# A change to a kernel

A Trainium2 kernel in Tile. Each change is traced through the code before it is run; then its result is given, and at the end why.

## The inputs

From the reference program:

~~~python
D_MODEL = 2048
BATCH = 1
SEQ = 256
DEPTH = 1
N_MIXERS = 2
N_META = 16
CONV_WIDTH = 31
HEAD_DIM = 64
N_HEADS = D_MODEL // HEAD_DIM
N_KV_HEADS = N_HEADS // 8
GROUP = N_HEADS // N_KV_HEADS
WINDOW = 128
BLOCK = 128
N_BUCKETS = 32
MAX_DISTANCE = 128
D_FF = ((8 * D_MODEL + 3 * 256 - 1) // (3 * 256)) * 256
QKV_WIDTH = (N_HEADS + 2 * N_KV_HEADS) * HEAD_DIM
RMS_EPS = 1e-6
LN_EPS = 1e-5
NEG_INF = -1e30
CHUNK = 64
FOX_HEADS = 8
FOX_HEAD_DIM = 128
FOX_WIDTH = FOX_HEADS * FOX_HEAD_DIM
Q_BLOCK = 128
FORGET_BIAS_INIT = 3.0
POOL_WINDOWS = (2, 4, 8, 16)
POOL_GROUPS = len(POOL_WINDOWS)
POOL_WIDTH = 1024
POOL_GROUP_DIM = POOL_WIDTH // POOL_GROUPS
N_BRANCHES = 2
IN_SPLITS = (
    FOX_WIDTH,
    2 * FOX_WIDTH,
    3 * FOX_WIDTH,
    3 * FOX_WIDTH + FOX_HEADS,
    3 * FOX_WIDTH + FOX_HEADS + POOL_WIDTH,
)
IN_COLS = 3 * FOX_WIDTH + FOX_HEADS + POOL_WIDTH + N_BRANCHES * D_MODEL
PEER_HEADS = 8
PEER_KEYS = 128
PEER_EXPERTS = PEER_KEYS * PEER_KEYS
def setup_inputs(seed=0):
    out = dict(first_inputs(seed))
    for name, value in second_inputs(seed + 1).items():
        if name != "x":
            out[name + "_2"] = value
    return out
def setup_inputs(seed=0):
    import zlib
    import numpy as np
    out = dict(_drawn_inputs(seed))
    spreads = {}
    factors = {'norm_ffn_post': 3.568,
     'norm1_g_2': 5.072,
     'q_norm_g_2': 8.0,
     'k_norm_g_2': 22.011,
     'pool_scale_2': 17.574,
     'norm2_g_2': 30.344}
    for name, (base, spread) in spreads.items():
        noise = np.random.default_rng([zlib.crc32(name.encode()), seed]).standard_normal(out[name].shape)
        drawn = base * np.exp(spread * noise) if base else spread * noise
        out[name] = jnp.asarray(drawn.astype(out[name].dtype))
    for name, factor in factors.items():
        out[name] = (out[name] * factor).astype(out[name].dtype)
    return out
~~~

## The kernel

This version passes the check below. Parts that the changes do not touch are left out, as marked.

~~~python
import numpy as np
from contextlib import ExitStack
import concourse.bass as bass
from concourse import mybir
F32 = mybir.dt.float32
F32R = mybir.dt.float32r
U32 = mybir.dt.uint32
AF = mybir.ActivationFunctionType
ALU = mybir.AluOpType
P = 128
D = 2048
KD = 16
T = 256
TM = 272
FSPL = 4
FM = 11
NB = 3
UB, UW = 8, 1024
# ... lines 19 to 24 stand in the diff
NPE = {15: 16}
NA, NB2 = 3, 2
MDMA = 11
KM = 4
# ... lines 29 to 43 stand in the diff
class Weights:
    def __init__(self, K, srcs):
        self.K, self.srcs = K, srcs
        self.loaded = self.done = 0
        self.gate = ()
        self.raw, self.hl = {}, {}
    def load_to(self, n, step=UW):
        while self.loaded <= min(n, len(self.srcs) - 1):
# ... lines 52 to 58 stand in the diff
        self.load_to(i)
        self.hl[i] = self.K.whl.tile([P, 2, UW], F32R, tag="hl", name=f"wh{i}")
        self.K.nc.scalar.activation(self.hl[i][:, 0], self.raw[i], AF.Copy)
    def split_to(self, n, prio=PRIO):
        nc = self.K.nc
        while self.done <= min(n, len(self.srcs) - 1):
            i = self.done
            self.load_to(i)
            if self.srcs[i][1]:
                r = self.raw[i]
                with self.K.tc.high_priority(offset=prio), ExitStack() as ctx:
                    for g in self.gate:
                        ctx.enter_context(self.K.tc.issue_after(g.ins))
# ... lines 72 to 78 stand in the diff
    def H(self, i, o, n=P):
        return self.hl[i][:, 0, o:o + n]
    def L(self, i, o, n=P):
        return self.hl[i][:, 1, o:o + n]
class Kern:
    def __init__(self, ctx, tc, A, out):
        self.tc, self.nc, self.A, self.out = tc, tc.nc, A, out
        pool = lambda name, bufs, **k: ctx.enter_context(tc.tile_pool(name=name, bufs=bufs, **k))
        self.pool = pool
        self.cst = pool("cst", 1)
        self.wraw = pool("wraw", NRAW)
        self.whl = pool("whl", NHL)
        self.tmp = pool("tmp", 3)
        self.small = pool("small", 2)
        self.psA = pool("psA", 5, space=bass.MemoryType.PSUM)
        self.psB = pool("psB", 3, space=bass.MemoryType.PSUM)
# ... lines 95 to 104 stand in the diff
        self.hooks = []
        self.held = None
# ... lines 107 to 119 stand in the diff
        self.hooks.append([n, f])
    def run_hooks(self, n=1):
        for x in self.hooks:
            x[0] -= n
        due = [x for x in self.hooks if x[0] <= 0]
        self.hooks = [x for x in self.hooks if x[0] > 0]
        for x in due:
            with self.tc.issue_after(self.mm.ins):
                x[1]()
    def flush_hooks(self):
# ... lines 130 to 138 stand in the diff
    def f_block(self, ps, t, o, x, first, last, turn=False, n=T):
        w = [(2 * n, self.W.H(t, o)), (n, self.W.L(t, o))]
        for i, (c, b) in enumerate(w[::-1] if turn else w):
            self.mm = self.nc.tensor.matmul(ps[:, :c], b, x[:, :c], start=first and i == 0, stop=last and i == 1)
        self.run_hooks()
    def s_block(self, ps, t, o, x, first, last, one, n=T):
        nc = self.nc
        nc.tensor.matmul(ps[:, :n], self.W.H(t, o), x[:, :n], start=first, stop=False)
        nc.tensor.matmul(ps[:, :n], self.W.L(t, o), x[:, :n], start=False, stop=False)
        self.mm = self.end = nc.tensor.matmul(ps[:, :n] if one else ps[:, n:2 * n], self.W.H(t, o), x[:, n:2 * n],
                                              start=False, stop=last)
        self.run_hooks()
    def join(self, out, ps, n=T, m=P):
        nc = self.nc
        t = self.tmp.tile([P, T], F32, tag="join", name=self.nm("join"))
        nc.scalar.activation(t[:m], ps[:m, n:2 * n], AF.Copy)
        nc.vector.tensor_tensor(out=out, in0=ps[:m, :n], in1=t[:m], op=ALU.add)
    def split(self, hl, x):
        nc = self.nc
        n = x.shape[-1]
        nc.scalar.activation(hl[:, :n], x, AF.Copy)
        nc.vector.tensor_tensor(out=hl[:, n:2 * n], in0=x, in1=hl[:, :n].bitcast(F32), op=ALU.subtract)
    def root(self, r, v, a, x, scale=1.0, bias=0.0):
# ... lines 162 to 174 left out
    def warm(self, ins, n):
        nc = self.nc
        with self.tc.issue_after(ins.ins) if ins else ExitStack():
            ps = self.psB.tile([P, 512], F32, tag="b", name=self.nm("warm"))
            for _ in range(n):
                mm = nc.tensor.matmul(ps[:, :P], self.ones, self.ones, start=True, stop=True)
        return mm
    def rms(self, r, ps, v=None):
        t = lambda: self.tmp.tile([P, 2 * TM], F32, tag="sq", name=self.nm("v"), bufs=2)[:, :r.shape[-1]]
        self.root(r, t() if v is None else v, t(), ps, 1.0 / D, 1e-6)
    def start_rms(self):
        nc = self.nc
        t = lambda: self.tmp.tile([P, 2 * TM], F32, tag="sq", name=self.nm("v"), bufs=2)[:, :T]
        r, a, ss = t(), t(), self.ss[:, :T]
        nc.scalar.activation(r, ss, AF.Abs_reciprocal_sqrt, scale=1.0 / D)
# ... lines 190 to 195 left out
    def sumsq(self, m, x, bias=0.0):
# ... lines 197 to 202 left out
        if m == KD - 1:
            with self.tc.issue_after(self.end.ins):
                self.ss = self.psB.tile([P, 512], F32, tag="b", name=self.nm("ss"))
# ... lines 206 to 218 left out
    def consts(self):
        nc, A = self.nc, self.A
# ... lines 221 to 223 left out
        self.ident = c.tile([P, P], F32, name="ident")
        self.iota = c.tile([P, P], F32, name="iota")
# ... lines 226 to 234 left out
    def stream(self):
        A = self.A
        s = []
        self.first = {}
        def put(a, hl=True):
            u = len(s)
            for c in range(0, 2048, UW):
                s.append((a[:, c:c + UW], hl))
            return u
        def add(name, aps, hl=lambda i: True, head=False):
# ... lines 245 to 267 left out
            self.gl_tile[m] = put(A["gl"][m])
# ... lines 269 to 271 left out
                    self.gl_tile[j] = put(A["gl"][j])
# ... lines 273 to 277 left out
        self.W = Weights(self, s)
    def w_in_split(self, i):
        return i in W_IN_SPLIT
    def conv_stage(self):
        nc, A, W = self.nc, self.A, self.W
        with ExitStack() as ctx:
# ... lines 284 to 286 left out
            hg = self.xp.tile([P, KD, TM], F32, tag="X", name="hg")
# ... lines 288 to 339 left out
            t0 = self.first["w_in"]
# ... lines 341 to 431 left out
            for i in range(16):
# ... lines 433 to 435 left out
                pg = product(2 * i + 1)
# ... lines 437 to 442 left out
                    t = self.xp.tile([P, 8192], F32, tag="X", name="work")
# ... lines 444 to 458 left out
            with self.tc.issue_after(x.ins), self.tc.issue_after(y.ins):
                mm = diagonal_taps(15)
# ... lines 461 to 476 left out
            def scale(k, w):
# ... lines 478 to 480 left out
            def silu_of(j):
                nc.scalar.activation(conv[:, j], conv[:, j], AF.Silu, bias=self.col("ln_b")[:, j:j + 1],
                                     scale=self.col("ln_g")[:, j:j + 1])
# ... lines 484 to 525 left out
    def gemm_f(self, name, nm, x, evac, kd=KD, first=False, last=False, mid=None):
        W = self.W
        t0 = self.first[name]
        m = 0
        xk = (lambda k: x[k // 12][:, k % 12]) if isinstance(x, list) else (lambda k: x[:, k])
        def ev(m, ps):
            if self.held is None:
                evac(m, ps)
            else:
                self.held.append(lambda: evac(m, ps))
# ... lines 536 to 577 left out
    def post(self, y, h, gpre, nhl):
        nc = self.nc
        rb = self.r2
        def scale(k, w):
# ... lines 582 to 591 left out
        with self.tc.high_priority(offset=3 * PRIO), self.tc.manual_schedule(engines=ORDERED):
            it = self.start_rms()
# ... lines 594 to 616 left out
        return self.xp.tile([P, KD, 2 * cols], F32R, tag="X", name=name)
    def run(self):
        nc, tc = self.nc, self.tc
        self.consts()
        self.stream()
        self.sq = self.cst.tile([P, T], F32, name="sq")
        self.r2 = self.cst.tile([P, T], F32, name="r2")
        silu = self.conv_stage()
        with ExitStack() as late:
            big = self.big = late.enter_context(tc.tile_pool(name="big", bufs=1, reuse_waits="tile"))
            self.ex = late.enter_context(tc.tile_pool(name="ex", bufs=1, reuse_waits="tile"))
            self.t2 = late.enter_context(tc.tile_pool(name="t2", bufs=2, reuse_waits="tile"))
            h = self.bp.tile([P, KD, T], F32, tag="B", name="h")
            nc.scalar.dma_start(h, self.A["hT"][:, :, TM - T:])
            y = big.tile([P, KD, T], F32, tag="C", name="y")
            self.ffn_stage(h, y, silu)
            mg, hd = self.mix_stage(self.n, h)
            h = big.tile([P, KD, T], F32, tag="C", name="h3")
            nc.scalar.dma_start(h, hd)
            xn, acc = self.out_stage(mg, h)
            self.drain()
# ... lines 638 to 646 stand in the diff
            self.expert_out(xn, acc)
    def row_scale(self, h, dst, wait, hold, v=None):
        nc, tc = self.nc, self.tc
        w = self.big.tile([P, 4, 2, T], F32, tag="A2", name=self.nm("sqs"))
        s = w[:, 0]
        nc.scalar.activation(s, h[:, :2], AF.Square)
        for k in range(2, KD, 2):
            t = w[:, 1 + k // 2 % 3]
            nc.scalar.activation(t, h[:, k:k + 2], AF.Square)
            with tc.issue_after(self.after[1].ins):
# ... lines 657 to 660 left out
        def sums():
            ps = self.psB.tile([P, 512], F32, tag="b", name=self.nm("ss"))
# ... lines 663 to 667 left out
        self.hook(wait, sums)
    def ffn_stage(self, h, y, silu):
        nc, big, r2 = self.nc, self.big, self.r2
        def ev_out(gpost, bias):
            def f(m, ps):
                if m == KD - 1:
                    b, g = self.col(bias)[:, m:m + 1], self.col(gpost)[:, m:m + 1]
                    self.sumsq(m, ps[:, :T], b)
                    nc.vector.tensor_scalar(y[:, m], ps[:, :T], b, g, op0=ALU.add, op1=ALU.mult)
                    return
                t = self.tmp.tile([P, T], F32, tag="join", name=self.nm("join"))
                nc.scalar.activation(t, ps[:, T:], AF.Identity, bias=self.col(bias)[:, m:m + 1])
                nc.vector.tensor_tensor(out=y[:, m], in0=ps[:, :T], in1=t, op=ALU.add)
                self.sumsq(m, y[:, m])
                nc.scalar.activation(y[:, m], y[:, m], AF.Copy, scale=self.col(gpost)[:, m:m + 1])
# ... lines 683 to 686 left out
        mid = big.tile([P, FM, 2 * T], F32R, tag="A", name="mid")
        st = {}
        def ev_gu(q):
            def f(m, ps):
                g = self.tmp.tile([P, T], F32, tag="gu", name=self.nm("gu"), bufs=4)
                self.join(g, ps)
                nc.vector.tensor_tensor(out=g, in0=g, in1=r2, op=ALU.mult)
                if m % 2 == 0:
                    nc.scalar.activation(g, g, AF.Silu)
                    st["g"] = g
                else:
                    nc.vector.tensor_tensor(out=g, in0=g, in1=st["g"], op=ALU.mult)
                    self.split(mid[:, m // 2], g)
            return f
        def ev_dn(q):
            def f(m, ps):
                if q == FSPL - 1 and m == KD - 1:
                    nc.vector.tensor_tensor(out=y[:, m], in0=ps[:, :T], in1=y[:, m], op=ALU.add)
                    self.sumsq(m, y[:, m])
                    nc.scalar.activation(y[:, m], y[:, m], AF.Copy, scale=self.col("ffn_post")[:, m:m + 1])
                    return
                t = self.tmp.tile([P, T], F32, tag="join", name=self.nm("join"))
                nc.scalar.activation(t, ps[:, T:], AF.Copy)
                if q == 0:
                    nc.vector.tensor_tensor(out=y[:, m], in0=ps[:, :T], in1=t, op=ALU.add)
                else:
                    nc.vector.tensor_tensor(out=t, in0=ps[:, :T], in1=t, op=ALU.add)
                    nc.vector.tensor_tensor(out=y[:, m], in0=y[:, m], in1=t, op=ALU.add)
                if q == FSPL - 1:
# ... lines 716 to 726 stand in the diff
            [P, T], F32, tag=tag, name=self.nm(tag), bufs=bufs)
        misc = self.col("misc")
        qkv = big.tile([P, 3, 8, T], F32, tag="A", name="qkv")
        ex = self.ex
        rc = ex.tile([P, 4, 16], F32, name="rc")
        nc.scalar.dma_start(rc, self.A["rc"])
        mask = ex.tile([P, 3 * P], F32, name="mask")
        nc.scalar.dma_start(mask, self.A["mask"])
        pbs = []
        for i in range(3):
            b = ex.tile([P, 16 + T], F32, name=f"pb{i}")
            nc.vector.memset(b[:, :16], 0.0)
            pbs.append(b)
# ... lines 740 to 756 left out
        raw = tmp("gu", 4)[:, :128].rearrange("p (k c) -> p k c", k=16)
# ... lines 758 to 765 left out
            def f(m, ps):
                dst = qkv[:, w, m]
                s = tmp("sqk", bufs=3)
                self.join(dst, ps)
                nc.scalar.activation(s, dst, AF.Square)
                nc.scalar.activation(dst, dst, AF.Copy, scale=gq[:, :1] if w == 0 else misc[:, 9:10])
                def sums():
                    if m == 0:
                        stat[w] = self.acc()
                    nc.tensor.matmul(stat[w][:8, :T], self.pick[:, 7 - m:15 - m], s, start=m == 0, stop=m == 7)
                    if m == 7:
                        finish[w]()
                self.hook(HS, sums)
# ... lines 779 to 786 left out
        def norm_q():
            r = inv_norm(0)
            def turn():
                ps = self.psB.tile([P, 512], F32, tag="b", name=self.nm("qt"))
                for c in range(2):
                    nc.tensor.transpose(ps[:, 8 * c:8 * c + 8], r[:, c * P:c * P + P], self.ident[:8, :8])
                lf["rq"] = ex.tile([P, 16], F32, name="rq")
                nc.scalar.activation(lf["rq"], ps[:, :16], AF.Copy)
# ... lines 795 to 803 left out
        def fetch(hd):
            cbs[hd] = self.t2.tile([P, 2, T], F32, tag="cb", name=self.nm("cb"), bufs=2)
# ... lines 806 to 815 left out
        def values():
            t0 = self.first["v"]
            for cc in range(2):
# ... lines 819 to 831 left out
                def ev(cc=cc, pss=pss):
                    for c in range(2):
                        nc.scalar.activation(v_tok[:, c, cc * 512:cc * 512 + 512], pss[c], AF.Copy,
                                             scale=r3c[:, c:c + 1])
# ... lines 836 to 838 left out
        def forget():
# ... lines 840 to 843 left out
            def ev():
# ... lines 845 to 864 left out
                cs = ex.tile([8, T], F32, name="csum2")
# ... lines 866 to 882 left out
        oh = {}
        def scores(hd, cb):
# ... lines 885 to 888 left out
            def soft():
# ... lines 890 to 896 left out
                st = self.small.tile([P, 4], F32, tag="sst", name=self.nm("sst"), bufs=3)
# ... lines 898 to 926 left out
        oh["o"] = big.tile([P, 8, 2 * T], F32R, tag="C", name="oT")
# ... lines 928 to 939 left out
        hd = self.dram.tile([P, KD, T], F32, name="hd")
# ... lines 941 to 945 left out
        gl = {}
        def ev_gl(m, ps):
            if m >= NGE:
                gl[m] = self.t2.tile([P, 3 * P], F32, tag="probT" if m % 2 else "prob", name=self.nm("gl"))[:, :T]
# ... lines 950 to 952 left out
        def mm_gl(m):
            t0 = self.gl_tile[m]
# ... lines 955 to 982 left out
        mg = [big.tile([P, 12, 2 * T], F32R, tag="A", name="mgA")]
        for m in range(16):
# ... lines 985 to 987 left out
            t0 = self.br_tile[m]
# ... lines 989 to 995 left out
            def ev_br(m=m, pss=pss):
# ... lines 997 to 1005 left out
                if m == 12:
                    mg.append(big.tile([P, 4, 2 * T], F32R, tag="A2", name="mgB"))
# ... lines 1008 to 1011 left out
    def out_stage(self, mg, h):
        nc = self.nc
        acc = self.bp.tile([P, 2, D], F32, tag="B", name="yacc")
        def ev(m, ps):
            if m < KD - 1:
                t = self.tmp.tile([P, T], F32, tag="join", name=self.nm("join"))
                self.join(t, ps)
            else:
                t = ps[:, :T]
            nc.vector.tensor_tensor(out=h[:, m], in0=h[:, m], in1=t, op=ALU.add)
            self.sumsq(m, h[:, m])
# ... lines 1023 to 1035 left out
        def scale(k, w):
# ... lines 1037 to 1039 left out
        with self.tc.high_priority(offset=3 * PRIO), self.tc.manual_schedule(engines=ORDERED):
            copy = [tr(0), tr(2)]
            it = self.start_rms()
# ... lines 1043 to 1069 left out
    def query_stage(self, xn):
        nc = self.nc
        pk = self.pq
        self.start_lists()
        keys = pk.tile([P, 16, P], F32, name="keys")
        nc.scalar.dma_start(keys, self.A["keys"])
        val = [pk.tile([P, 8, 2, 16], F32, name=f"val{c}") for c in range(2)]
        idx = [pk.tile([P, 8, 2, 16], U32, name=f"idx{c}") for c in range(2)]
# ... lines 1078 to 1080 left out
        self.sel = [self.pk.tile([P, 3, P], F32, name=f"sel{c}") for c in range(2)]
        NEG = -3.4e38
        def top16(v, i, s):
            t = self.tmp.tile([P, T], F32, tag="join", name=self.nm("tk"))[:, :s.shape[-1]]
            nc.vector.max(out=v[:, :8], in_=s)
            nc.vector.max_index(i[:, :8], v[:, :8], s)
            nc.vector.match_replace(out=t, in_to_replace=v[:, :8], in_values=s, imm_value=NEG)
            nc.vector.max(out=v[:, 8:], in_=t)
            nc.vector.max_index(i[:, 8:], v[:, 8:], t)
        def cand(hd, c):
            t = self.tmp.tile([P, T], F32, tag="gu", name=self.nm("cand"), bufs=4)
            nc.vector.tensor_tensor(out=t.rearrange("p (a b) -> p a b", a=16),
                                    in0=val[c][:, hd, 0].unsqueeze(2).to_broadcast([P, 16, 16]),
                                    in1=val[c][:, hd, 1].unsqueeze(1).to_broadcast([P, 16, 16]), op=ALU.add)
            top16(top[c][:, hd], pos[c][:, hd], t)
            if hd == 7:
                self.choose(c, val, idx, top, pos, idf)
        def ev(m, ps):
            hd, half = m // 2, m % 2
            q = self.tmp.tile([P, T], F32, tag="gu", name=self.nm("qT"), bufs=4)
            self.join(q, ps)
            def mm():
# ... lines 1103 to 1114 stand in the diff
        nc, pk = self.nc, self.pq
        U = lambda nm: pk.tile([P, P], U32, tag="ci", name=self.nm(nm), bufs=2)
        X = mybir.AxisListType.X
        def decode():
            nc.vector.tensor_copy(idf[c], idx[c])
            a, b = U("a"), U("b")
            p = pos[c].rearrange("p h s -> p (h s)")
            nc.vector.tensor_scalar(a, p, 4, None, op0=ALU.logical_shift_right)
            nc.vector.tensor_scalar(b, p, 15, None, op0=ALU.bitwise_and)
            ab = pk.tile([P, 2, P], F32, tag="ab", name=self.nm("ab"), bufs=2)
            nc.vector.tensor_copy(ab[:, 0], a)
# ... lines 1126 to 1133 stand in the diff
                out=t, in0=ab[:, w].rearrange("p (h s) -> p h s", h=8)[:, h0:h0 + 4].unsqueeze(3)
                .to_broadcast([P, 4, 16, 16]),
                in1=self.iota[:, :16].unsqueeze(1).unsqueeze(1).to_broadcast([P, 4, 16, 16]), op=ALU.is_equal)
            nc.vector.tensor_tensor(out=t, in0=t, in1=idf[c][:, h0:h0 + 4, w].unsqueeze(2).to_broadcast([P, 4, 16, 16]),
                                    op=ALU.mult)
            nc.vector.tensor_reduce(self.sel[c][:, w].rearrange("p (h s) -> p h s", h=8)[:, h0:h0 + 4], t, axis=X,
                                    op=ALU.add)
        def gates():
            g = self.sel[c][:, 2].rearrange("p (h s) -> p h s", h=8)
            nc.vector.tensor_tensor(out=g, in0=top[c], in1=top[c][:, :, 0:1].to_broadcast([P, 8, 16]), op=ALU.subtract)
            nc.scalar.activation(g, g, AF.Exp)
            def norm():
                s = pk.tile([P, 8], F32, tag="gsum", name=self.nm("gs"), bufs=2)
                nc.vector.tensor_reduce(s, g, axis=X, op=ALU.add)
# ... lines 1148 to 1221 stand in the diff
        self.eid = lp.tile([P, P], F32, name="eid")
        for x, a in ((self.tri, "tri"), (self.eid, "eid")):
            nc.scalar.dma_start(x, self.A[a])
# ... lines 1225 to 1238 stand in the diff
        b = w[:, 3072:3072 + 2 * NJ].rearrange("p (k j) -> p k j", k=2)
        nc.vector.tensor_scalar(b, self.used[:, :, ND:], 0.0, None, op0=ALU.is_gt)
        nc.vector.tensor_tensor(out=f[:, 1], in0=b[:, 0], in1=b[:, 1], op=ALU.mult)
        nc.vector.tensor_tensor(out=f[:, 0], in0=b[:, 0], in1=f[:, 1], op=ALU.subtract)
        nc.vector.tensor_tensor(out=f[:, 2], in0=b[:, 1], in1=f[:, 1], op=ALU.subtract)
        nc.vector.scalar_tensor_tensor(out=b[:, 1], in0=b[:, 0], scalar=-1.0, in1=f[:, 2], op0=ALU.mult,
                                       op1=ALU.subtract)
        nc.vector.tensor_scalar(f[:, 3], b[:, 1], 1.0, None, op0=ALU.add)
        for x in a:
            nc.vector.memset(x[:, :257], 0.0)
        def mm():
            x = w[:, :N]
            ps = [self.psB.tile([P, 512], F32, tag="b", name=self.nm("cls")) for _ in range(2)]
            nc.tensor.matmul(ps[0][:, :N], self.tri, x, start=True, stop=True)
            nc.tensor.matmul(ps[1][:, :N], self.ones, x, start=True, stop=True)
            nc.scalar.activation(r, ps[0][:, :N], AF.Copy)
            nc.scalar.activation(a[0][:, 257:], ps[1][:, :N - 1], AF.Copy)
            for i in range(9):
                scan(i)
            place()
# ... lines 1259 to 1262 left out
        def place():
# ... lines 1264 to 1268 left out
            nc.vector.scalar_tensor_tensor(out=self.more, in0=x[:1, 3 * NJ:3 * NJ + 1], scalar=P * E1 + 0.5,
                                           in1=y[:1, 1:2], op0=ALU.is_gt, op1=ALU.add)
            nc.vector.tensor_tensor(out=r, in0=r, in1=x, op=ALU.add)
            nc.vector.tensor_tensor(out=r, in0=r, in1=w[:, :N], op=ALU.mult)
            nc.vector.tensor_tensor(out=r[:, :2 * NJ], in0=r[:, :2 * NJ], in1=r[:, 2 * NJ:], op=ALU.add)
            nc.vector.tensor_tensor(out=r[:, :NJ], in0=r[:, :NJ], in1=r[:, NJ:2 * NJ], op=ALU.add)
            scatter()
        def scatter():
            U = lambda nm: self.pg.tile([P, NJ], U32, tag="ui", name=nm, bufs=3)
            n, q, k = U("n"), U("q"), U("k")
            v = b.rearrange("p k j -> p (k j)")
            nc.vector.tensor_copy(n, r[:, :NJ])
            nc.vector.tensor_scalar(q, n, 127, None, op0=ALU.bitwise_and)
            nc.vector.tensor_scalar(k, n, 7, None, op0=ALU.logical_shift_right)
            nc.vector.tensor_copy(v[:, :NJ], q)
            nc.vector.tensor_copy(v[:, NJ:], k)
# ... lines 1285 to 1314 stand in the diff
            self.gemm_f("U", U1, xn, ev_a)
            self.budget = 2.6
        else:
            self.gemm_f("U2", P - U1, xn, lambda j, ps: ev_a(j + U1, ps))
    def expert_out(self, xn, acc):
        nc, tc = self.nc, self.tc
        both = (0, 1)
        one = [(b, (0,), True) for b in range(S1)] + [(b, (1,), True) for b in range(E0, E1)]
        two = [(b, both, True) for b in range(S1, E0)]
        seq, k = [(j, both, False) for j in range(ND)], 0
        for i, x in enumerate(one):
            seq.append(x)
            m = (i + 1) * len(two) // len(one)
            seq += two[k:m]
            k = m
        rest = [(b, (0,), True) for b in range(E0, E1)] + [(b, both, True) for b in range(E1, NJ)] + \
# ... lines 1331 to 1346 stand in the diff
                b, cs, listed = x
# ... lines 1348 to 1356 stand in the diff
                    for o in range(0, D, UW):
                        h = self.whl.tile([P, 2, UW], F32R, tag="hl", name=self.nm("vh"))
                        nc.scalar.activation(h[:, 0], r[:, o:o + UW], AF.Copy)
                        z = nc.vector.tensor_tensor(out=h[:, 1], in0=r[:, o:o + UW], in1=h[:, 0].bitcast(F32),
                                                    op=ALU.subtract)
                        hl[x].append(h)
                return z
            def prepare_hidden(x):
                a, cs = ag.pop(x), slice(x[1][0], x[1][-1] + 1)
                m = vp.tile([P, 2, P], F32, tag="vm", name=self.nm("vm"), bufs=2)
                h = hid[x] = vp.tile([P, 2, 2, P], F32R, tag="hid", name=self.nm("hid"), bufs=3)
                with tc.high_priority(offset=PRIO):
                    nc.vector.tensor_tensor(out=m[:, cs], in0=a[:, cs, :P], in1=a[:, cs, P:], op=ALU.mult)
                    nc.scalar.activation(h[:, 0, cs], m[:, cs], AF.Copy)
                    nc.vector.tensor_tensor(out=h[:, 1, cs], in0=m[:, cs], in1=h[:, 0, cs].bitcast(F32),
                                            op=ALU.subtract)
# ... lines 1373 to 1376 left out
            def products(x, pss, first, last):
                for c in x[1]:
                    xh, xl = hid[x][:, 0, c], hid[x][:, 1, c]
                    for q in range(4):
                        w = hl[x][q // 2]
                        o = q % 2 * 512
                        ps = pss[c][q]
                        for i, (l, r) in enumerate(((xh, 0), (xh, 1), (xl, 0))):
                            nc.tensor.matmul(ps, l, w[:, r, o:o + 512], start=first[c] == x and i == 0,
                                             stop=last[c] == x and i == 2)
# ... lines 1387 to 1406 stand in the diff
                               for c in both]
# ... lines 1408 to 1414 stand in the diff
                pass
            v = nc.values_load(self.more, min_val=0, max_val=3)
            with tc.If(v > 0):
                for _ in run(rest):
                    pass
def build(tc, A, out):
    with ExitStack() as ctx:
        Kern(ctx, tc, A, out).run()
# ... lines 1423 to 1477 left out
def kernel(**inputs):
# ... lines 1479 to 1483 left out
    arrays, A = {}, {}
    for name, a in laid.items():
        arrays[f"in_{name}_dram"] = a
        A[name] = nc.dram_tensor(f"in_{name}_dram", a.shape, mybir.dt.from_np(a.dtype), kind="ExternalInput").ap()
# ... lines 1488 to 1492 left out
~~~

## The check

Each version is built for the chip and then run in the instruction-level simulator with its race detector on. The run must end, and the outputs must be finite and agree with the reference within bounds. A version can fail by a data race, a semaphore race, a deadlock, NaN or inf, wrong values, a read of memory that it has not written, or a refusal by the build. The simulator fills memory that was never written with NaN and refuses most reads of bytes that still belong to an earlier tile. Tile gives a tile its slot at its first write; tiles of one tag take their slots in the order in which the code first writes them, while other ready work may be reordered; a deadlock over slots is found when the kernel is built. The race detector takes semaphore waits and drains, with what follows from them, as order. Queue order serves between TensorE's matmuls and transposes, except in the row-tile case below; on another engine it does not order a compute instruction's write after an earlier compute instruction's read, whatever the distance. It also counts as data races, when nothing orders them, two engines on one PSUM bank and 32-partition quadrant, reads included; two matmuls from different row tiles of one tiling mode into one bank and quadrant; and two Pool instructions in which different Q7 cores both read or both write the same 16 partitions, the cores being counted from each operand's start partition. A wait on an engine's compute instruction covers its earlier compute instructions. Most reads of SBUF or PSUM bytes last written under another tensor's name are refused, padding included.

## Change 1, to the kernel above

~~~diff
--- before.py
+++ after.py
@@ -19,6 +19,7 @@
 NRAW, NHL, LOOK = 4, 7, 5
 NGE = 8
 PRIO, HPRIO = 700, 100
+DATA = mybir.DependencyInfo(mybir.DependencyClass.Sync, mybir.DependencyReason.DATA)
 ORDERED = {mybir.EngineType.DVE, mybir.EngineType.Activation}
 NUP, LAG = 4, 3
 NACT = [0, 0] + [8] * 13 + [0]
@@ -29,15 +30,13 @@
 SPE, SPL, SPM, HI, SPL2 = 65, 66, 67, 70, (68, 68, 68, 69, 70, 70, 70, 70)
 HG, HM, HS, HC2, HT, HV = 19, 38, 14, 6, 24, 8
 KS = 2
-CH, BU = 4, 3.8
+CH = 4
 U1 = 120
-ND = 4
+ND = 2
 NJ = 128 - ND
-S1, E0, E1 = 26, 79, 108
-NLS = 8
-GT = 32
-HG2, GP = 10, 32
+S1, E0, E1 = 27, 81, 110
 LV = 4, 3, 2, 2
+JF, JL, GP = ((37, 2), (67, 1.4)), 119, 16
 W_IN_SPLIT = range(4, 32, 2)
 COLS = ["mix_pre", "b_a", "b_g", "b_dw", "ln_g", "ln_b", "b_out", "mix_post",
         "ffn_pre", "ffn_post", "n1", "n2", "misc"]
@@ -52,7 +51,7 @@
             i = self.loaded
             r = self.K.wraw.tile([P, UW], F32, tag="raw", name=f"wr{i}")
             for o in range(0, UW, step):
-                self.K.nc.sync.dma_start(r[:, o:o + step], self.srcs[i][0][:, o:o + step])
+                self.last = self.K.nc.sync.dma_start(r[:, o:o + step], self.srcs[i][0][:, o:o + step])
             self.raw[i] = r
             self.loaded += 1
     def high(self, i):
@@ -72,7 +71,8 @@
                     if i not in self.hl:
                         self.high(i)
                     h = self.hl[i]
-                    nc.vector.tensor_tensor(out=h[:, 1], in0=r, in1=h[:, 0].bitcast(F32), op=ALU.subtract)
+                    self.split = nc.vector.tensor_tensor(out=h[:, 1], in0=r, in1=h[:, 0].bitcast(F32),
+                                                         op=ALU.subtract)
             self.done += 1
             if self.srcs[i][1]:
                 self.load_to(i + NRAW)
@@ -95,10 +95,13 @@
         self.dram = pool("dram", 1, space=bass.MemoryType.DRAM)
         self.xp = pool("xp", 1)
         self.bp = pool("bp", 1)
-        self.ag = self.dram.tile([2 * P * P, 2 * P], F32, name="ag")
-        self.agv = self.ag.rearrange("(c i j) t -> c i j t", c=2, i=P)
-        self.ls = [self.dram.tile([P * P, 1], F32, name=f"ls{k}") for k in range(NLS)]
-        self.side = []
+        self.ag = [self.dram.tile([P * P * 2 * P, 1], F32, name=f"ag{c}") for c in range(2)]
+        self.rows = [x.rearrange("(e t) o -> e (t o)", t=2 * P) for x in self.ag]
+        self.agv = [x.rearrange("(i j t) o -> i j (t o)", i=P, j=P) for x in self.ag]
+        self.ls = self.dram.tile([P * P, 1], F32, name="ls")
+        self.wrote = {}
+        self.plan = {}
+        self.side, self.late = [], []
         self.credit = 0
         self.budget = 2.6
         self.uid = 0
@@ -107,13 +110,15 @@
     def nm(self, s):
         self.uid += 1
         return f"{s}_{self.uid}"
-    def aside(self, cost, f):
-        self.side.append((cost, f))
+    def aside(self, cost, f, late=False):
+        (self.late if late else self.side).append((cost, f))
+    def next(self):
+        return (self.side or self.late).pop(0)
     def tick(self, t, prio=PRIO):
         self.W.split_to(t + LOOK, prio)
         self.credit = min(self.credit, 0) + self.budget
-        while self.side and self.credit > 0:
-            c, f = self.side.pop(0)
+        while (self.side or self.late) and self.credit > 0:
+            c, f = self.next()
             self.credit -= c
             f()
     def hook(self, n, f):
@@ -130,9 +135,9 @@
         while self.hooks:
             self.run_hooks(99)
     def drain(self):
-        while self.side or self.hooks:
-            while self.side:
-                self.side.pop(0)[1]()
+        while self.side or self.late or self.hooks:
+            while self.side or self.late:
+                self.next()[1]()
             self.flush_hooks()
     def acc(self):
         return self.psA.tile([P, 512], F32, tag="acc", name=self.nm("acc"))
@@ -638,9 +643,8 @@
         with ExitStack() as late:
             self.lp = late.enter_context(tc.tile_pool(name="lp", bufs=1, reuse_waits="tile"))
             with ExitStack() as ctx:
-                self.gctx, self.qctx = ctx, ExitStack()
-                self.pk = ctx.enter_context(tc.tile_pool(name="pk", bufs=1, reuse_waits="tile"))
-                self.pq = self.qctx.enter_context(tc.tile_pool(name="pq", bufs=1, reuse_waits="tile"))
+                self.pg = ctx.enter_context(tc.tile_pool(name="pg", bufs=1, reuse_waits="tile"))
+                self.pk = self.pq = ctx.enter_context(tc.tile_pool(name="pq", bufs=1, reuse_waits="tile"))
                 self.query_stage(xn)
                 self.expert_in(xn)
                 self.drain()
@@ -716,11 +720,27 @@
                     self.sumsq(m, y[:, m])
                     nc.scalar.activation(y[:, m], y[:, m], AF.Copy, scale=self.col("ffn_post")[:, m:m + 1])
             return f
+        self.zeros()
         for q in range(FSPL):
             self.gemm_f(f"gu{q}", 2 * FM, n, ev_gu(q), first=q == 0, mid=(lambda: self.row_scale(h, r2, HG, True)) if q == 0 else None)
             self.gemm_f(f"dn{q}", 16, mid, ev_dn(q), kd=FM, last=q == FSPL - 1)
         self.n = self.xnew("n3", T)
         self.post(y, h, "n1", self.n)
+    def zeros(self):
+        nc = self.nc
+        z = self.cst.tile([P, P], F32, name="zero")
+        nc.vector.memset(z, 0.0)
+        def put(c, j):
+            with self.tc.issue_after(self.W.last.ins):
+                if c < 2:
+                    x = nc.sync.dma_start(self.agv[c][:, j:j + GP, P:], z.unsqueeze(1).to_broadcast([P, GP, P]))
+                else:
+                    x = nc.sync.dma_start(self.ls.rearrange("(p b) o -> p (b o)", p=P), z)
+            self.wrote.setdefault(f"z{c}", []).append(x)
+        for c in range(2):
+            for j in range(0, P, GP):
+                self.aside(2.4, lambda c=c, j=j: put(c, j))
+        self.aside(2.4, lambda: put(2, 0))
     def mix_stage(self, n, h):
         nc, big, W, r3 = self.nc, self.big, self.W, self.r2
         tmp = lambda tag, bufs=3: (self.t2 if tag == "sqk" else self.tmp).tile(
@@ -1103,12 +1123,13 @@
                 ps = self.psB.tile([P, 512], F32, tag="b", name=self.nm("ss"))
                 for c in range(2):
                     nc.tensor.matmul(ps[:, c * P:c * P + P], q[:, c * P:c * P + P], keys[:, m], start=True, stop=True)
-                s = pk.tile([P, T], F32, tag="ss", name=self.nm("ss"), bufs=8)
+                s = pk.tile([P, T], F32, tag="ss", name=self.nm("ss"), bufs=16)
                 nc.scalar.activation(s, ps[:, :T], AF.Copy)
                 for c in range(2):
-                    self.aside(1.1, lambda c=c: top16(val[c][:, hd, half], idx[c][:, hd, half], s[:, c * P:c * P + P]))
+                    self.aside(1.1, lambda c=c: top16(val[c][:, hd, half], idx[c][:, hd, half], s[:, c * P:c * P + P]),
+                               c == 1)
                     if half == 1:
-                        self.aside(2.1, lambda c=c: cand(hd, c))
+                        self.aside(2.1, lambda c=c: cand(hd, c), c == 1)
             self.hook(13, mm)
         self.gemm_f("query", 16, xn, ev, first=True)
     def choose(self, c, val, idx, top, pos, idf):
@@ -1126,8 +1147,8 @@
             nc.vector.tensor_copy(ab[:, 1], b)
             for w in range(2):
                 for h0 in (0, 4):
-                    self.aside(3.6, lambda w=w, h0=h0: look(ab, w, h0))
-            self.aside(1.0, gates)
+                    self.aside(3.6, lambda w=w, h0=h0: look(ab, w, h0), c == 1)
+            self.aside(1.0, gates, c == 1)
         def look(ab, w, h0):
             t = pk.tile([P, 4, 16, 16], F32, tag="look", name=self.nm("look"))
             nc.vector.tensor_tensor(
@@ -1148,74 +1169,49 @@
                 r = pk.tile([P, 8], F32, tag="grcp", name=self.nm("gr"), bufs=2)
                 nc.vector.reciprocal(r, s)
                 nc.vector.tensor_tensor(out=g, in0=g, in1=r.unsqueeze(2).to_broadcast([P, 8, 16]), op=ALU.mult)
-                turn()
+                self.put_gates(c)
             norm()
-        def turn():
-            ps = self.psB.tile([P, 512], F32, tag="b", name=self.nm("selT"))
-            for w in range(3):
-                nc.tensor.transpose(ps[:, w * P:w * P + P], self.sel[c][:, w], self.ident)
-            st = self.pk.tile([P, 3, P], F32, name=f"selT{c}")
-            nc.scalar.activation(st.rearrange("p w t -> p (w t)"), ps[:, :3 * P], AF.Copy)
-            gh = self.pk.tile([P, 2, P], F32R, name=f"gh{c}")
-            self.split(gh.rearrange("p w t -> p (w t)"), st[:, 2])
-            gh = gh.bitcast(F32)
-            self.budget = BU
-            for t0 in range(0, P, 2):
-                self.aside(2.0, lambda t0=t0: self.gate_step(c, st, gh, t0))
-        self.aside(0.6, decode)
-    def gate_step(self, c, st, gh, t0):
-        nc, pk = self.nc, self.pk
-        if self.qctx:
-            self.qctx.close()
-            self.qctx = None
-            self.pg = self.gctx.enter_context(self.tc.tile_pool(name="pg", bufs=1, reuse_waits="tile"))
-        o1 = pk.tile([P, 2, P], F32R, tag="o1", name=self.nm("o1"), bufs=3)
-        oh = pk.tile([P, 2, P], F32, tag="oh", name=self.nm("oh"), bufs=3)
-        o2 = pk.tile([P, 2, 2, P], F32R, tag="o2", name=self.nm("o2"), bufs=3)
-        for w, o in enumerate((o1, oh)):
-            nc.vector.tensor_tensor(out=o, in0=self.iota.unsqueeze(1).to_broadcast([P, 2, P]),
-                                    in1=st[:, w, t0:t0 + 2].unsqueeze(2).to_broadcast([P, 2, P]), op=ALU.is_equal)
-        for u in range(2):
-            for w in range(2):
-                g = gh[:, w, t0 + u:t0 + u + 1]
-                if t0 % 8 == 6:
-                    nc.vector.tensor_scalar(o2[:, u, w], oh[:, u], g, None, op0=ALU.mult)
-                else:
-                    nc.scalar.activation(o2[:, u, w], oh[:, u], AF.Copy, scale=g)
-        def mm():
-            ps = self.psB.tile([P, 512], F32, tag="b", name=self.nm("g"))
-            for u in range(2):
-                nc.tensor.matmul(ps[:, u * 2 * P:(u + 1) * 2 * P], o1[:, u], o2[:, u].rearrange("p w j -> p (w j)"),
-                                 start=True, stop=True)
-            ev(ps)
-        def ev(ps):
-            if t0 % GT == 0:
-                self.gch = self.pg.tile([P, P, GT], F32, tag="gch", name=self.nm("gch"), bufs=2)
-            v = ps.rearrange("p (t w j) -> p t w j", t=2, w=2)
-            t = self.tmp.tile([P, 2, P], F32, tag="join", name=self.nm("gl"))
-            nc.scalar.activation(t, v[:, :, 1], AF.Copy)
-            nc.vector.tensor_tensor(out=self.gch[:, :, t0 % GT:t0 % GT + 2].rearrange("p j t -> p t j"),
-                                    in0=v[:, :, 0], in1=t, op=ALU.add)
-            if t0 % GT == GT - 2:
-                g = self.gch
-                end = c == 1 and t0 == P - 2
-                if end:
-                    use(g, 0)
-                    use(g, 64)
-                    self.classes()
-                self.side[:0] = [(0.1, lambda j=j: store(g, j)) for j in range(0, P, GP)] + [
-                    (1.5, lambda j=j: use(g, j)) for j in (0, 64) if not end]
-        def store(g, j):
-            nc.sync.dma_start(self.agv[c][:, j:j + GP, P + t0 + 2 - GT:P + t0 + 2], g[:, j:j + GP])
-        def use(g, j):
-            u = self.used[:, c, j:j + 64]
-            if t0 < GT:
-                nc.vector.tensor_reduce(u, g[:, j:j + 64], axis=mybir.AxisListType.X, op=ALU.add)
-            else:
-                r = self.pg.tile([P, 64], F32, tag="use", name=self.nm("use"), bufs=2)
-                nc.vector.tensor_reduce(r, g[:, j:j + 64], axis=mybir.AxisListType.X, op=ALU.add)
-                nc.vector.tensor_tensor(out=u, in0=u, in1=r, op=ALU.add)
-        self.hook(HG2, mm)
+        self.aside(0.6, decode, c == 1)
+    def write(self, key, x, others):
+        for k in others:
+            if self.wrote.get(k):
+                self.tc.declare_no_dep(x.ins, group=k, reason="other cells")
+        self.tc.add_to_no_dep_group(key, x.ins)
+        self.wrote.setdefault(key, []).append(x)
+    def behind(self, x, *keys):
+        for k in keys:
+            w = self.wrote[k]
+            for y in w[-8:] if k[0] in "gl" else w:
+                self.tc.add_manual_dep(x.ins, y.ins.name, DATA)
+        return x
+    def put_gates(self, c):
+        nc, lp = self.nc, self.lp
+        f = lp.tile([P, P], F32, name=f"cell{c}")
+        at = lp.tile([P, P], U32, name=f"cells{c}")
+        s = self.sel[c]
+        nc.vector.scalar_tensor_tensor(out=f, in0=s[:, 0], scalar=float(P), in1=s[:, 1], op0=ALU.mult, op1=ALU.add)
+        nc.vector.tensor_scalar(at, f, 2.0 * P, self.tok, op0=ALU.mult, op1=ALU.add)
+        for k in range(P):
+            x = nc.gpsimd.indirect_dma_start(self.ag[c], bass.IndirectOffsetOnAxis(ap=at[:, k:k + 1], axis=0),
+                                             s[:, 2, k:k + 1], None)
+            self.behind(x, f"z{c}")
+            self.write(f"g{c}", x, (f"g{c}", f"a{c}"))
+        j, step = JF[c]
+        for p in range(P // GP):
+            self.plan.setdefault(j + int(step * p), []).append(lambda p=p: self.read_gates(c, p, j + int(step * p)))
+    def read_gates(self, c, p, j):
+        nc = self.nc
+        g = self.pg.tile([P, GP, P], F32, tag="gr", name=self.nm("gr"), bufs=4)
+        with self.tc.issue_after(self.W.last.ins):
+            x = nc.sync.dma_start(g, self.agv[c][:, p * GP:p * GP + GP, P:])
+        self.behind(x, f"g{c}")
+        self.write(f"r{c}", x, (f"a{c}",))
+        def use():
+            with self.tc.issue_after(self.W.split.ins):
+                nc.vector.tensor_reduce(self.used[:, c, p * GP:p * GP + GP], g, axis=mybir.AxisListType.X, op=ALU.add)
+            if c == 1 and p == P // GP - 1:
+                self.classes()
+        self.plan.setdefault(j + (2 if c == 0 else 3), []).append(use)
     def start_lists(self):
         nc, lp = self.nc, self.lp
         self.tri = lp.tile([P, P], F32, name="tri")
@@ -1225,14 +1221,13 @@
         self.used = lp.tile([P, 2, P], F32, name="used")
         self.at = lp.tile([P, NJ], U32, name="at")
         self.more = lp.tile([1, 1], mybir.dt.int32, name="more")
-        self.lst = lp.tile([P, 2, P], U32, name="lst")
-        z = lp.tile([P, P], F32, name="zero")
-        nc.gpsimd.memset(z, 0.0)
-        for x in self.ls:
-            nc.gpsimd.dma_start(x.rearrange("(p b) o -> p (b o)", p=P), z)
+        self.lst = lp.tile([P, P], U32, name="lst")
+        self.lb = lp.tile([P, P], F32, name="lb")
+        self.tok = lp.tile([P, 1], F32, name="tok")
+        nc.vector.tensor_scalar(self.tok, self.eid[:, :1], 1.0 / P, float(P), op0=ALU.mult, op1=ALU.add)
     def classes(self):
         nc, N = self.nc, 4 * NJ
-        w = self.pg.tile([P, 4096], F32, tag="gch", name="order", bufs=2)
+        w = self.pg.tile([P, 4096], F32, name="order")
         f = w[:, :N].rearrange("p (k j) -> p k j", k=4)
         r = w[:, 512:512 + N]
         a = [w[:, 1024 * (1 + i):1024 * (1 + i) + 256 + N] for i in range(2)]
@@ -1285,30 +1280,28 @@
             nc.vector.scalar_tensor_tensor(out=self.at, in0=v[:, :NJ], scalar=float(P), in1=v[:, NJ:], op0=ALU.mult,
                                            op1=ALU.add)
             for j in range(NJ):
-                nc.gpsimd.indirect_dma_start(self.ls[j % NLS],
-                                             bass.IndirectOffsetOnAxis(ap=self.at[:, j:j + 1], axis=0),
-                                             self.eid[:, ND + j:ND + j + 1], None)
+                x = nc.gpsimd.indirect_dma_start(self.ls, bass.IndirectOffsetOnAxis(ap=self.at[:, j:j + 1], axis=0),
+                                                 self.eid[:, ND + j:ND + j + 1], None)
+                self.behind(x, "z2")
+                self.write("l", x, ("l",))
+            self.behind(nc.gpsimd.dma_start(self.lb, self.ls.rearrange("(p b) o -> p (b o)", p=P)), "l")
+            self.plan.setdefault(JL, []).append(take)
+        def take():
+            with self.tc.issue_after(self.W.split.ins):
+                nc.vector.tensor_copy(self.lst, self.lb)
         self.hook(20, mm)
-    def read_lists(self, lb):
-        for k, x in enumerate(self.ls):
-            self.nc.gpsimd.dma_start(lb[:, k], x.rearrange("(p b) o -> p (b o)", p=P))
-    def sum_lists(self, lb):
-        nc = self.nc
-        n = NLS
-        while n > 2:
-            n //= 2
-            nc.vector.tensor_tensor(out=lb[:, :n], in0=lb[:, :n], in1=lb[:, n:2 * n], op=ALU.add)
-        nc.vector.tensor_tensor(out=lb[:, 0], in0=lb[:, 0], in1=lb[:, 1], op=ALU.add)
-        nc.vector.tensor_copy(self.lst[:, 0], lb[:, 0])
-        nc.vector.tensor_scalar(self.lst[:, 1], lb[:, 0], float(P * P), None, op0=ALU.add)
     def expert_in(self, xn, second=False, after=None):
         nc = self.nc
         def ev_a(j, ps):
             t = self.tmp.tile([P, T], F32, tag="gu", name=self.nm("a"), bufs=4)
             self.join(t, ps)
             nc.scalar.activation(t, t, AF.Gelu_apprx_tanh)
-            nc.scalar.dma_start(self.agv[:, :, j, :P].rearrange("c i t -> i c t"),
-                                t.rearrange("p (c t) -> p c t", c=2))
+            for c in range(2):
+                x = nc.scalar.dma_start(self.agv[c][:, j, :P], t[:, c * P:c * P + P])
+                self.write(f"a{c}", x, (f"g{c}", f"a{c}", f"r{c}"))
+            for k in sorted(k for k in self.plan if k <= j):
+                for f in self.plan.pop(k):
+                    f()
             if after:
                 after(j)
         if not second:
@@ -1331,16 +1324,14 @@
             [(b, (1,), True) for b in range(S1)]
         with ExitStack() as ctx:
             vp = ctx.enter_context(tc.tile_pool(name="vp", bufs=1, reuse_waits="tile"))
-            lb = vp.tile([P, NLS, P], F32, name="lb")
-            self.read_lists(lb)
             vj = self.A["V"].rearrange("(i j) d -> j i d", j=P)
             raw, ag, hl, hid = {}, {}, {}, {}
-            rows = lambda c, b: bass.IndirectOffsetOnAxis(ap=self.lst[:, c, b:b + 1], axis=0)
+            rows = lambda b: bass.IndirectOffsetOnAxis(ap=self.lst[:, b:b + 1], axis=0)
             def fetch(x):
                 b, cs, listed = x
                 raw[x] = vp.tile([P, D], F32, tag="vr", name=self.nm("vr"), bufs=4)
                 if listed:
-                    nc.gpsimd.indirect_dma_start(raw[x], None, self.A["V"], rows(0, b))
+                    nc.gpsimd.indirect_dma_start(raw[x], None, self.A["V"], rows(b))
                 else:
                     nc.sync.dma_start(raw[x], vj[b])
             def fetch_hidden(x):
@@ -1348,9 +1339,11 @@
                 ag[x] = vp.tile([P, 2, 2 * P], F32, tag="vx", name=self.nm("vx"), bufs=4)
                 if listed:
                     for c in cs:
-                        nc.gpsimd.indirect_dma_start(ag[x][:, c], None, self.ag, rows(c, b))
+                        y = nc.gpsimd.indirect_dma_start(ag[x][:, c], None, self.rows[c], rows(b))
+                        self.behind(y, f"g{c}", f"a{c}")
                 else:
-                    nc.sync.dma_start(ag[x], self.agv[:, :, b].rearrange("c i t -> i c t"))
+                    for c in cs:
+                        self.behind(nc.sync.dma_start(ag[x][:, c], self.agv[c][:, b]), f"g{c}")
             def prepare_v(x):
                 r, hl[x] = raw.pop(x), []
                 with tc.high_priority(offset=PRIO):
@@ -1387,20 +1380,14 @@
                         if last[c] == x:
                             collect(ps, c, q)
                 del hid[x], hl[x]
-            def run(seq, known=-9):
+            def run(seq):
                 first = [[x for x in seq if c in x[1]][0] for c in both]
                 last = [[x for x in seq if c in x[1]][-1] for c in both]
                 n = len(seq)
                 for i in range(-LV[0], n):
                     for f, l in zip((fetch, fetch_hidden, prepare_hidden, prepare_v), LV):
-                        if 0 <= i + l < n and (i + l < known or i + LV[3] >= known):
-                            z = f(seq[i + l])
-                    if i + LV[3] == known - 1:
-                        with tc.issue_after(z.ins):
-                            self.sum_lists(lb)
-                        for f, l in ((fetch, LV[0]), (fetch_hidden, LV[1])):
-                            for k in range(known, i + l + 1):
-                                f(seq[k])
+                        if 0 <= i + l < n:
+                            f(seq[i + l])
                     if i == 0:
                         pss = [[self.acc() if 4 * c + q > 2 else
                                 self.psB.tile([P, 512], F32, tag="b", name=self.nm("out")) for q in range(4)]
@@ -1408,7 +1395,7 @@
                     if i >= 0:
                         products(seq[i], pss, first, last)
                     yield
-            it = run(seq, ND)
+            it = run(seq)
             self.expert_in(xn, True, lambda j: j >= P - LV[0] and next(it))
             self.drain()
             for _ in it:
~~~

### Trace

1. The hunks in order.
 - Constants: DATA, a Sync dependency. BU, NLS, GT and HG2 go. ND=2, so NJ=126. S1,E0,E1=27,81,110. JF, JL=119, GP=16.
 - Weights: keeps `last` (sync load) and `split` (vector subtract).
 - Kern: `ag` becomes two DRAM tiles [4194304,1] with views `rows` and `agv`. There is one `ls`, plus `wrote`, `plan` and the queue `late`.
 - aside/next/tick/drain: a second queue.
 - run: pools pg and pq, with pk = pq.
 - zeros: 8 sync DMAs per c into columns P: of agv[c], and one into ls.
 - query: tag ss bufs 8 to 16. c==1 work goes to late.
 - choose: turn and gate_step (the one-hot matmuls) are gone. put_gates, read_gates, write and behind are new.
 - start_lists/classes: tok, lb and a one-plane lst. "order" gets its own tag.
 - scatter: 126 DMAs into one ls, then a read into lb and take().
 - expert_in: two activation-queue DMAs per j, then the plan runs.
 - expert_out: gathers from rows[c]. `known` is gone.

2. Zeros. z is written by `nc.vector.memset(z, 0.0)` before any put. For each c, j=0,16,...,112 covers all 128 j in columns 128..255. Queueing happens in ffn_stage, and the drain after out_stage empties both queues, so `wrote["z0"]`, `["z1"]` and `["z2"]` are full before query_stage. Each scatter calls `self.behind(x, f"z{c}")`, and "z" is not in "gl", so all eight are named. The zeroing precedes the scatters.

3. Index arithmetic. tok = eid[:, :1]/128 + 128. If eid[p,j] is 128p+j, as the V row lookup needs, tok is 128+p. f = 128*sel0+sel1, at most 16383. at = 256*f+tok, at most 4194303, which is below 2^24 and inside ag[c]. Row f and column 128+p match `agv[c][..., P:]`. Legal and exact.

4. Who writes column halves? a writes touch [:, j, :P] and g writes touch P:, so the no-dep between a and g is over disjoint bytes. r reads P: only, so its no-dep with a is also disjoint.

5. The g against g no-dep: `self.write(f"g{c}", x, (f"g{c}", f"a{c}"))` with reason "other cells". Do two of the 128 scatters ever name one cell? Scatter k writes, for token p, the cell of the expert in slot k = 16*head + s. Within one DMA the partitions are different tokens, so the cells differ. Within one head the 16 candidates are distinct key pairs. Across heads nothing separates them: `keys[:, m]` differs per head, but every head numbers the same 128x128 experts (`self.A["V"]` has one row per pair). Two heads may choose the same expert for one token.

6. How often? There are 28 pairs of heads with 256 slot pairs each, which is 7168 per token over 16384 experts, about 0.44 per token if the choices are spread. Over 256 tokens that is about a hundred repeated cells. With that expectation, a draw with none is not credible.

7. What did the old code do with them? `nc.tensor.matmul(... o1[:, u], o2[:, u] ...)` contracts over the 128 slots, so two slots with the same (i,j) were added. The new DMA has no accumulate argument. The Trainium skill's DMA page says each duplicate write goes out on its own and one lands, which here happens across DMAs. One gate is lost, so the value is wrong whatever the timing.

8. Are the two writes ordered? The only explicit dependency of a scatter is on z. The automatic WAW between scatters is switched off by declare_no_dep. All are issued on gpsimd, but the skill's DMA page says two DMAs through the same queue or engine are not ordered and that only the completion semaphore orders them. Could an unseen wait on one of the 8 DMA-SW semaphores order them by reuse? Even if k waited for k-8, neighbouring heads have 28 slot pairs closer than 8. Seven neighbours make 196 pairs, times 256/16384, about 3 collisions per c pair of halves together. So unordered same-cell writes remain likely, and without that wait almost all hundred are unordered.

9. `w[-8:]` in behind: does it cover 128 scatters? There are 8 DMA-SW lanes. If DMAs rotate over them, the last eight carry each lane's final count, and a full count needs every earlier increment. The lane rule is not printed, so this stays a smaller open point, not a finding.

10. The ls scatter is now also g-style (`self.write("l", x, ("l",))`). Are its cells distinct? f[:,0..3] are c0 only, both, c1 only, and 1-b0-f2 = neither, which partition the experts. Positions are therefore meant to be unique, though place() is partly left out. Nothing here shows a duplicate.

11. Timing of the plan. Reads for c=1 start at j=67 and the last is 67+int(1.4*7)=76, with use at 79, then classes, and mm 20 hooks later. take is at 119, and `k <= j` catches late entries. The first listed fetch is at i=-2, i.e. j=126. lst is written by then if the queue keeps pace. The cost is about 50 per c against 2.6 per tick, which is small over 120 columns.

12. Gathers. The first listed hidden fetch is i=-1 at j=127. The a writes for j=127 come before `after(j)`, so `wrote["a{c}"]` holds all 128. Unlisted fetches keep the automatic dependency on a.

13. PSUM, operands and space. tok is a [P,1] SBUF scalar, the U32 output comes from Vector arithmetic, and the Pool DMAs touch no PSUM. ss grows by 8 KiB per partition while the selT, gh, o1, oh, o2 and gch tiles leave, so no full total can be formed or is needed.

14. Weighing. The repeated cells are the fault. It shows first as unordered DMA writes to the same DRAM bytes during the run, and otherwise as a lost gate in the comparison. The race is met before the outputs are compared, so a data race on ag[c] between two gate scatters is forecast, with wrong values as the alternative if the detector does not resolve indirect targets.

Verdict before the run: it fails with a data race (chance of passing: 6 in 100).

### Result

The version was refused by the build.

~~~text
ValueError: Not enough space for pool "pq" with 42.125 kb per partition, max_allocated=0 in MemoryType.SB. There was 16.375 kb per partition left
  Pool allocated at kernel.py:647
  line 1477, in kernel: build(tc, A, out)
  line 1408, in build: with ExitStack() as ctx:
~~~

## Trying a fix

The build refuses pool "pq": 42.125 kb asked, 16.375 kb left per partition. Of its printed tags, `ss` 16, `keys` 8, `look` 4, `sel` 3, `ab` 2 and `ci` 1 give about 34 kb; the rest is likely the lists of scores and indices. Pool "pg", now opened beside it, holds `gr` 32, `order` 16 and `ui` 1.5. The old code closed "pq" before opening "pg"; the change keeps both. The repair must free 25.75 kb. Closing "pq" early may not do, if half 0 is read before half 1 is finished. Dead bytes will: `order` is first written after every score is used, saving 16; `keys` has the shape of a `gr` tile and is done first, saving 8; three `gr` buffers save 8.

~~~diff
--- before.py
+++ after.py
@@ -1092,5 +1092,6 @@
         pk = self.pq
         self.start_lists()
-        keys = pk.tile([P, 16, P], F32, name="keys")
+        keys = self.pg.tile([P, GP, P], F32, tag="gr", name="keys", bufs=3)
+        scores = pk.tile([P, 16, T], F32, tag="order", name="scores")
         nc.scalar.dma_start(keys, self.A["keys"])
         val = [pk.tile([P, 8, 2, 16], F32, name=f"val{c}") for c in range(2)]
@@ -1124,5 +1125,5 @@
                 for c in range(2):
                     nc.tensor.matmul(ps[:, c * P:c * P + P], q[:, c * P:c * P + P], keys[:, m], start=True, stop=True)
-                s = pk.tile([P, T], F32, tag="ss", name=self.nm("ss"), bufs=16)
+                s = scores[:, m]
                 nc.scalar.activation(s, ps[:, :T], AF.Copy)
                 for c in range(2):
@@ -1202,5 +1203,5 @@
     def read_gates(self, c, p, j):
         nc = self.nc
-        g = self.pg.tile([P, GP, P], F32, tag="gr", name=self.nm("gr"), bufs=4)
+        g = self.pg.tile([P, GP, P], F32, tag="gr", name=self.nm("gr"), bufs=3)
         with self.tc.issue_after(self.W.last.ins):
             x = nc.sync.dma_start(g, self.agv[c][:, p * GP:p * GP + GP, P:])
@@ -1228,5 +1229,5 @@
     def classes(self):
         nc, N = self.nc, 4 * NJ
-        w = self.pg.tile([P, 4096], F32, name="order")
+        w = self.pk.tile([P, 4096], F32, tag="order", name="order")
         f = w[:, :N].rearrange("p (k j) -> p k j", k=4)
         r = w[:, 512:512 + N]
~~~

The saving is 32 kb against 25.75 needed, so about 6.25 kb stay free. On the planned columns at most three `gr` tiles are live at once, and `scores` has all its uses before `order`. The space refusal should go. The repeated cells of step 5 remain behind it: two unordered scatters may write one gate cell, or one gate is lost. That second fault keeps the chance low. Chance of passing: 24 in 100.

The patched version failed with a data race.

~~~text
RaceCondition: Single-core race (core 0)
WRITE(ag0_84) without proper synchronization with prior op WRITE(ag0_84) that updates DMASW0_49 to 160, but this WRITE only waited on DMASW0_49 >= 144. Both are SDMA packets (numbered per (queue, engine) ring, over the whole run, in the order their producers registered them): prior is packet #72 on SWDGE queue 0 (qPoolDynamic) engine 2; current is packet #75 on SWDGE queue 0 (qPoolDynamic) engine 2: same ring (engine 2), but no packet from #72 up to (not including) #75 carries DMB or WB, and a bit on the later packet itself orders nothing before it. Remedy: DMB or WB on the earlier packet (or  [cut]
[cut]
~~~

### A second try, on top of the first

The first try's cause held: the space refusal is gone and the fault it hid now shows, the one of steps 5 to 8. Two writes overlap in ag0: the prior, packet #72, raises DMASW0_49 to 160, but the current one, packet #75, waited only for 144, one DMA of 16 short. Both are on engine 2's ring, which does not order a write after an earlier write. The rest is cut. `declare_no_dep` over group g took away the wait between scatters, though two heads may name one cell. Order alone would still lose a gate. The repair sums the gates of equal cells per token, so every duplicate writes the total, and drops g from the scatter's excluded groups. The `ls` positions are meant to be unique.

~~~diff
--- before.py
+++ after.py
@@ -1193,9 +1193,16 @@
         nc.vector.scalar_tensor_tensor(out=f, in0=s[:, 0], scalar=float(P), in1=s[:, 1], op0=ALU.mult, op1=ALU.add)
         nc.vector.tensor_scalar(at, f, 2.0 * P, self.tok, op0=ALU.mult, op1=ALU.add)
+        total = lp.tile([P, P], F32, name=f"total{c}")
+        for k in range(0, P, 8):
+            t = self.pk.tile([P, 8, P], F32, tag="look", name=self.nm("same"))
+            nc.vector.tensor_tensor(out=t, in0=f[:, k:k + 8].unsqueeze(2).to_broadcast([P, 8, P]),
+                                    in1=f.unsqueeze(1).to_broadcast([P, 8, P]), op=ALU.is_equal)
+            nc.vector.tensor_tensor(out=t, in0=t, in1=s[:, 2].unsqueeze(1).to_broadcast([P, 8, P]), op=ALU.mult)
+            nc.vector.tensor_reduce(total[:, k:k + 8], t, axis=mybir.AxisListType.X, op=ALU.add)
         for k in range(P):
             x = nc.gpsimd.indirect_dma_start(self.ag[c], bass.IndirectOffsetOnAxis(ap=at[:, k:k + 1], axis=0),
-                                             s[:, 2, k:k + 1], None)
+                                             total[:, k:k + 1], None)
             self.behind(x, f"z{c}")
-            self.write(f"g{c}", x, (f"g{c}", f"a{c}"))
+            self.write(f"g{c}", x, (f"a{c}",))
         j, step = JF[c]
         for p in range(P // GP):
~~~

Without g among the excluded groups, Tile orders the 128 scatters of a half by completion waits, and each repeated cell receives the same summed gate whichever write comes last. The cells stay exact below 2^24, so equality is safe. The two totals take 1 kb of about 6.25 free; the chunks fit the `look` slot of 4 kb. The longer chain delays the reads of the gates, and a later race over `ls` or the gathers may still be hidden. Chance of passing: 64 in 100.

The patched version passed the check.

The runs confirm that the space sufficed and that the summed gates with ordered scatters pass; the patched version was not run on a chip, and no hunk was tested alone. The patch cures the lost gate but over-orders: by step 5 the 16 slots of one head never share a cell, so waits between heads would do. It gives up the overlap of the scatters. "half 0 is read before half 1 is finished" rests on a schedule partly left out, so it is a guess.

## Why change 1 failed

The rule that decides the refusal comes from the message: pools open together must fit together in a partition. `self.qctx.close()` in `gate_step` had kept them apart.

The second rule is the one of step 8, as it holds for writes: one queue or engine does not order a DMA's write after an earlier DMA's write; a completion semaphore does. The one-hot matmuls had protected equal cells by adding their gates; where plain scatters may name one cell twice, the last such write must carry the sum, and the check asks for an order between those writes as well.

On a chip. The build refuses this version, so no program exists and nothing reaches a chip.

The trace in hindsight. Step 13 went wrong: "so no full total can be formed or is needed". It counted tiles that leave (`selT`, `gh`, `o1`, `oh`, `o2`, `gch`), but did not ask which pools are now open together.

A printed lower bound sufficed: `wraw` 16, `whl` 56, tag `X` 32, tag `B` 16, and `join`, `sq`, `gu` 11.25 give 131.25 KiB. Adding `gr` and `order` (48) and the printed `pq` tiles (38.125) gives 217.375 KiB, above the roughly 208 KiB the Trainium skill's SBUF page calls usable on trn2.

Steps 5 and 8 were borne out once the space was found: the first try's run ended in a data race between writes to one of the `ag` tensors. The printed part of the message names the tensor and not the cells, so a repeated cell is inferred; the `ls` scatters, which keep their `declare_no_dep` and passed, fit this. That run stopped before outputs were compared, so the lost gate of step 7 was not seen on its own. The ranking in step 14 still failed, since a build refusal comes before any run. In the patched version the scatters of one half wait for one another, so the `w[-8:]` doubt of step 9 no longer matters for the gates.

To carry over. When a change alters which pools are open together, or the sizes of their tiles, add up every pool open at that point from the printed shapes and `bufs`. A lower bound above the usable SBUF already decides the case, even with some tiles left out. When a scatter replaces a sum, ask whether two writes can name one cell before dropping the sum or the order between them.
